# A change to a kernel

A Trainium2 kernel in raw Bass. Each change is traced through the code before it is run; then its result is given, and at the end why.

## The inputs

From the reference program:

~~~python
D_MODEL = 1024
BATCH = 1
SEQ = 512
DEPTH = 1
D_MIX = D_MODEL
HEAD_SIZE = 64
RWKV_DIM = D_MIX // 2
RWKV_HEADS = RWKV_DIM // HEAD_SIZE
POOL_DIM = D_MIX - RWKV_DIM
POOL_WINDOWS = (2, 4, 8, 16)
POOL_GROUPS = len(POOL_WINDOWS)
POOL_GROUP_DIM = POOL_DIM // POOL_GROUPS
DECAY_LORA = max(32, int(round(1.8 * D_MODEL ** 0.5 / 32)) * 32)
AAA_LORA = max(32, int(round(1.8 * D_MODEL ** 0.5 / 32)) * 32)
GATE_LORA = max(32, int(round(0.6 * D_MODEL ** 0.8 / 32)) * 32)
N_DIR = 2
RWKV_IN = 3 * RWKV_DIM + N_DIR * DECAY_LORA + N_DIR * AAA_LORA + GATE_LORA
D_IN = RWKV_IN + POOL_DIM
RWKV_SPLITS = (RWKV_DIM, 2 * RWKV_DIM, 3 * RWKV_DIM,
               3 * RWKV_DIM + N_DIR * DECAY_LORA,
               3 * RWKV_DIM + N_DIR * DECAY_LORA + N_DIR * AAA_LORA)
GN_EPS = 64e-5
RMS_EPS = 1e-5
N_KEYS = 128
N_EXPERTS = N_KEYS * N_KEYS
PEER_HEADS = 8
PEER_TOPK = 16
PEER_QDIM = 256
PEER_KHALF = PEER_QDIM // 2
PEER_BLOCK = 128
CHUNK = 64
N_PREV_CHUNKS = 8
def setup_inputs(seed=0):
    out = dict(first_inputs(seed))
    for name, value in second_inputs(seed + 1).items():
        if name != "x":
            out[name + "_2"] = value
    return out
def setup_inputs(seed=0):
    import zlib
    import numpy as np
    out = dict(_drawn_inputs(seed))
    spreads = {}
    factors = {'k_k': 3.299,
     'ln_x_w': 3.224,
     'ln_x_b': 3.119,
     'n1_g_2': 5.155,
     'n2_g_2': 5.327,
     'rel_bias_2': 4.732,
     'n3_g_2': 7.283,
     'nf_g_2': 2.781}
    for name, (base, spread) in spreads.items():
        noise = np.random.default_rng([zlib.crc32(name.encode()), seed]).standard_normal(out[name].shape)
        drawn = base * np.exp(spread * noise) if base else spread * noise
        out[name] = __import__('jax').numpy.asarray(drawn.astype(out[name].dtype))
    for name, factor in factors.items():
        out[name] = (out[name] * factor).astype(out[name].dtype)
    return out
~~~

## The kernel

This version passes the check below. Parts that the changes do not touch are left out, as marked.

~~~python
import numpy as np
from contextlib import ExitStack
import concourse.bass as bass
from concourse import mybir
F32 = mybir.dt.float32
F32R = mybir.dt.float32r
U32 = mybir.dt.uint32
ALU = mybir.AluOpType
ACT = mybir.ActivationFunctionType
AX = mybir.AxisListType
P = 128
T = 512
TT = T // P
# ... lines 14 to 47 left out
CONSTS = [("ident", 128), ("ones", 128), ("heads", 128), ("swap", 128),
# ... lines 49 to 56 left out
class Signals:
    being_cleared = frozenset()
    def __init__(self, nc, ctx):
        self.nc, self.used = nc, []
        ctx.callback(self.close)
    def __call__(self, name):
        free = next(n for n in self.nc.free_semaphores if n not in Signals.being_cleared)
        self.used.append(self.nc.alloc_semaphore(name, num=free))
        return self.used[-1]
    def close(self):
        Signals.being_cleared = frozenset(sem.num for sem in self.used)
        self.nc.clear_and_free_semaphores(self.used)
# ... lines 69 to 74 left out
    def wait(self, back=0):
# ... lines 76 to 79 left out
def hold(eng, sem, value, pace):
    eng.wait_ge(sem, value)
    eng.sem_inc(pace, 1)
def bcast(ap, axis, n):
    dims = [list(x) for x in ap.ap]
# ... lines 85 to 93 left out
class Norm:
    def __init__(self, nc, ctx, tag, x, weight, ones, eps, normed=None, sq=None, arrive=(), width=T, rstd=None):
        def sb(name, *dims):
            return ctx.enter_context(nc.sbuf_tensor(f"{tag}_{name}", [P, *dims], F32))
# ... lines 98 to 123 left out
def gemm(nc, tag, w, kt, operands, nblocks, evacuation, norm=None, early=None, following=None, width=T, slots=SLOT, weights=None):
    with ExitStack() as ctx:
        signal = Signals(nc, ctx)
        if weights:
            raw, w_hi, w_lo = weights
# ... lines 129 to 137 left out
        ev.out, ev.done, ev.free, ev.own, ev.half, ev.split = out, signal(f"{tag}_products"), signal(f"{tag}_banks_free"), signal(
            f"{tag}_own"), signal(f"{tag}_half"), signal(f"{tag}_split")
# ... lines 140 to 151 left out
        if norm:
            total = ctx.enter_context(nc.psum_tensor(f"{tag}_total", [P, T], F32))[:, 0:width]
# ... lines 154 to 175 left out
        def part(high):
# ... lines 177 to 185 left out
            for q, piece in enumerate(pieces):
# ... lines 187 to 193 left out
        def _(sp):
            def first():
                arrive = list(zip(norm.arrive, x_in)) if norm else []
                for q, piece in enumerate(pieces):
# ... lines 198 to 200 left out
                if not pieces:
                    sp.sem_inc(w_in[0], 16)
                for n in range(1, slots):
                    if n == 1 and early and early.second:
                        sp.sem_inc(w_in[1], 16)
# ... lines 206 to 217 left out
        def _(pe):
# ... lines 219 to 242 left out
            for b in range(RING):
                products(0, b, True)
                if norm and b == 1:
# ... lines 246 to 248 left out
                    nc.tensor.matmul(total[:, :], norm.ones, norm.sq[:, 0], start=True, stop=True).then_inc(summed, 1)
# ... lines 250 to 258 left out
        def _(act):
# ... lines 260 to 281 left out
            def start():
                act.sem_inc(ev.free, RING)
                if not pieces:
                    act.sem_inc(rounded, 1)
# ... lines 286 to 294 left out
            def first_turn():
# ... lines 296 to 300 left out
                nc.scalar.activation(norm.rstd[:, :], total[:, :], ACT.Sqrt, bias=norm.epst[:, 0:1],
# ... lines 302 to 313 left out
        def _(dve):
# ... lines 315 to 336 left out
            def start():
                if norm:
                    nc.vector.memset(norm.epst[:, :], norm.eps).then_inc(scaled, 1)
                if not pieces:
                    dve.sem_inc(parted, 1)
# ... lines 342 to 475 left out
def ffn_out_and_norm(nc, w, raw, a_hi, a_lo, x, scale, weight, consts, eps, store, early, unit):
    with ExitStack() as ctx:
        signal = Signals(nc, ctx)
        def sb(name, *shape, dt=F32):
            return ctx.enter_context(nc.sbuf_tensor(name, [P, *shape], dt))
# ... lines 481 to 485 left out
        total = ctx.enter_context(nc.psum_tensor("nf_total", [P, TT, T], F32))
# ... lines 487 to 500 left out
        half = [slice(0, T // 2), slice(T // 2, T)]
# ... lines 502 to 516 left out
        def _(pe):
            one = consts("ones")[:, 0:1]
            def first_blocks(h):
                pe.wait_ge(summed, tail - 1)
                for t in tiles[h]:
                    nc.tensor.matmul(total[:, t, 0:1], acc[:, tile(t)], one, start=True, stop=False)
            def last_block(h):
                pe.wait_ge(squared, tail + h + 1)
                for t in tiles[h]:
                    mm = nc.tensor.matmul(total[:, t, 0:1], sq[:, tail % 2, tile(t)], one, start=False, stop=True)
                mm.then_inc(totals, 1)
            def spread_out(h):
                pe.wait_ge(free, tail - 1 + h)
                pe.wait_ge(inverted, h + 1)
                for t in tiles[h]:
                    column = bcast(rstd[:, t:t + 1], 1, P)[:, :, 0]
                    mm = nc.tensor.matmul(out[:, spread_bank[h], tile(t)], column, consts("ident"), start=True, stop=True)
# ... lines 534 to 574 left out
        def _(act):
# ... lines 576 to 578 left out
            for q, piece in enumerate(pieces):
# ... lines 580 to 591 left out
            for h in range(2):
# ... lines 593 to 595 left out
                nc.scalar.activation(root[:, tiles[h].start:tiles[h].stop], total[:, tiles[h].start:tiles[h].stop, 0], ACT.Sqrt,
                                     bias=epst[:, 0:1], scale=1.0 / D).then_inc(rooted, 1)
        @block.vector
        def _(dve):
# ... lines 600 to 618 left out
            for q, piece in enumerate(pieces):
# ... lines 620 to 679 left out
def front(nc, io, x, x_in, const_sb, consts, vec, ar, bk, v, w_end, saved):
    gate_dram, bonus_dram, pool_dram = (s.rearrange("p (a t) -> p a t", a=PAIRS) for s in saved)
    w, weight = io["w_in"], vec("norm1")
    with ExitStack() as ctx:
        signal = Signals(nc, ctx)
        def sb(name, *shape, dt=F32):
            return ctx.enter_context(nc.sbuf_tensor(name, [P, *shape], dt))
# ... lines 687 to 733 left out
        SHIFTS = {n: j for j, n in enumerate(n for n, b in enumerate(ORDER1) if b < B_POOL)}
# ... lines 735 to 744 left out
        def made(b):
            return SHIFTS[ORDER1.index(b)] + 1
# ... lines 747 to 754 left out
        two_users = list(TWO)
# ... lines 756 to 761 left out
        def _(sp):
            for q, piece in enumerate(pieces):
# ... lines 764 to 895 left out
        def _(act):
# ... lines 897 to 955 left out
            for q, piece in enumerate(pieces):
# ... lines 957 to 995 left out
        def _(dve):
# ... lines 997 to 1060 left out
            def sums(g):
# ... lines 1062 to 1065 left out
                dve.wait_ge(free, ORDER1.index(B_POOL + g) + 1)
# ... lines 1067 to 1076 left out
                for e, at in enumerate(ends):
                    o.add(a.tensor_tensor(dst[:, at], src[:, first + at.start:first + at.stop], edge[:, g, e], ALU.mult))
                o.wait()
                for e, at in enumerate(ends):
# ... lines 1081 to 1096 left out
            for q, piece in enumerate(pieces):
# ... lines 1098 to 1150 left out
class OutFirst:
    def __init__(self, nc, ctx, w, pool_src):
        def sb(name, *shape, dt=F32):
            return ctx.enter_context(nc.sbuf_tensor(name, [P, *shape], dt))
# ... lines 1155 to 1158 left out
        b, half = OUT_UNITS[u]
        return self.w[b * P:(b + 1) * P, half * PAIRS * P:(half + 1) * PAIRS * P].rearrange("p (k n) -> p k n", n=P)
def recurrence(nc, ar, bk, v, w_end, consts, o, line, lines, first):
    with ExitStack() as ctx:
        signal = Signals(nc, ctx)
        def sb(name, *shape):
            return ctx.enter_context(nc.sbuf_tensor(name, [P, 2, *shape, HEAD], F32))
# ... lines 1166 to 1232 left out
        def _(gp):
# ... lines 1234 to 1256 left out
            def add_identity(c):
                for d in both:
# ... lines 1259 to 1261 left out
                    for h, own in enumerate(halves):
# ... lines 1263 to 1274 left out
        def _(pe):
# ... lines 1276 to 1283 left out
            tiles = [(p, h, own, halves[1 - h]) for p in range(PAIRS) for h, own in enumerate(halves)]
            for i in TURNS:
# ... lines 1286 to 1391 left out
                if inside(n):
                    for d in both:
                        scalar("N", c, d)
                        for p in range(PAIRS):
                            for b in both:
                                for h, own in enumerate(halves):
# ... lines 1398 to 1528 left out
class Lead:
    def __init__(self, nc, w, weight):
# ... lines 1531 to 1535 left out
        self.hi, self.lo = (at(f"h2_{n}", QUERY_AT + (3 * SLOT * P + j * T) * KD * 4, KD, T, dt=F32R) for j, n in enumerate(("hi", "lo")))
# ... lines 1537 to 1542 left out
def mixer_out(nc, o, x, lnw, lnb, consts, saved_in, gate, bonus, sel, first, free_rows, hi, lo, lead):
    with ExitStack() as ctx:
        signal = Signals(nc, ctx)
# ... lines 1546 to 1551 left out
        rounded, parted, used, free = map(signal, ("w_out_rounded", "w_out_parted", "w_out_used", "w_out_evacuated"))
# ... lines 1553 to 1560 left out
        unit_of = {unit: u for u, unit in enumerate(OUT_UNITS)}
# ... lines 1562 to 1581 left out
        def _(pe):
# ... lines 1583 to 1599 left out
            def products(b, half, begin, last):
# ... lines 1601 to 1613 left out
                mm.then_inc(used, 1)
# ... lines 1615 to 1635 left out
        def _(act):
            def high(u):
                s = u % OUT_RING
                act.wait_ge(w_in[s], 16 * (u // OUT_RING))
                act.wait_ge(used, u - OUT_RING + 1)
# ... lines 1641 to 1684 left out
        def _(dve):
# ... lines 1686 to 1713 left out
            def evacuate(b):
                dve.wait_ge(used, unit_of[b, 0] + 1)
# ... lines 1716 to 1741 left out
            def sum_squares(k):
                if k:
                    dve.wait_ge(x_squared, k + 1)
                    if k >= 2:
                        dve.wait_ge(x_summed, k - 1)
                    total = lead.squares[:, 0]
                    a.tensor_tensor(total, total, lead.squares[:, 1 + k % 2], ALU.add).then_inc(x_summed, 1)
            for b in range(6):
                low(b + 8)
                evacuate(b)
                if b:
                    low_h(b - 1)
                    sum_squares(b - 1)
            low(14)
            low(15)
            low_h(5)
            sum_squares(5)
            for n in range(SLOT):
                dve.wait_ge(query_rounded, n + 1)
                a.tensor_tensor(lead.w_parts[:, n, 1], lead.raw[:, n], lead.w_parts[:, n, 0].bitcast(F32), ALU.subtract)
            evacuate(6)
            low_h(6)
            sum_squares(6)
            evacuate(7)
SLOTS_IN_GROUP = 1
GROUPS = 8
ROUND = SLOTS_IN_GROUP * GROUPS
ROUNDS = SLOTS // ROUND
ID_SLOTS = 16
PIECES = 8
N_QUERY = 2 * PH
HEAD_GROUPS = tuple(slice(h, h + 1) for h in range(PH))
HEAD_HALVES = (slice(0, PH // 2), slice(PH // 2, PH))
RAW, PARTS = 2, 3
BETWEEN = (GROUPS // 2 - 1, GROUPS - 1)
# ... lines 1777 to 1782 stand in the diff
FIRST_AT = {**{first + piece: (0, piece, HEAD_GROUPS[g], g) for g, first in GROUP_FROM.items() for piece in range(PIECES)},
            **{SECOND_FROM + 8 * n // 3: (1, n % PIECES, HEAD_HALVES[n // PIECES], len(HEAD_GROUPS) + n // PIECES) for n in range(2 * PIECES)}}
EARLY_UNTIL = {"spare": JOINED - 1, "second": JOINED - 1, "third": JOINED - 1, "h2": JOINED - 1, "query8": 24, "query12": 54}
LATE_PLACES = ("late0", "late1", "late3", "late4", "spare", "late5", "late6", "h2")
def places():
    place, freed_by, last = [], [], {}
    for at in range(SLOTS):
        if at < JOINED:
            free = [name for name, until in EARLY_UNTIL.items() if at <= until]
            name = min(free, key=lambda name: last.get(name, -1))
        else:
            name = LATE_PLACES[at % GROUPS]
        place.append(name)
        freed_by.append(last.get(name))
        last[name] = at
    return place, freed_by
PLACE_OF, FREED_BY = places()
LAST_IN = {name: max(at for at in range(SLOTS) if PLACE_OF[at] == name) for name in EARLY_UNTIL}
BACK_TURN, BACK_ADD, BACK_SQUARE, BACK_SUM, BACK_ROOT, BACK_SCALE = 1, 3, 3, 4, 5, 6
NEXT_SQUARE, NEXT_SUM, NEXT_ROOT, NEXT_INVERT = 7, 8, 9, 10
THIRD_AT = {(0, 1): 0, (1, 0): 1, (1, 1): 2, (2, 1): 3, (3, 0): 4, (3, 1): 5, (4, 1): 6, (5, 0): 7, (5, 1): 8, (6, 1): 9,
            (7, 0): 10, (7, 1): 11, (8, 1): 12, (9, 0): 13, (9, 1): 14, (10, 1): 15}
SCORE_LAST = 11
LAST_AT = {(12, 1): 0, (13, 1): 1, (14, 1): 2, (15, 1): 3}
LAST_TICK = {2 + 4 * (piece - 4): (piece,) for piece in range(4, 2 * PIECES)}
HALF = T // 2
TICK_TURN, TICK_ADD, TICK_SQUARE, TICK_SUM, TICK_ROOT, TICK_SCALE = 1, 4, 5, 8, 10, 12
TICK_EXPS = (8, 40)
TICK_NEXT = {"split": 14, "square": 15, "low": 17, "sum": 19, "root": 21, "invert": 23}
LATE_NEXT = {"split": 76, "square": 77, "low": 79, "sum": 81, "root": 83, "invert": 85}
UNITS_OF = [(0, n, 0, KD) for n in range(2 * KF)] + [(1, n, k, min(KD, KF - k)) for n in range(KD) for k in range(0, KF, KD)]
N_UNITS, N_BLOCKS = len(UNITS_OF), 2 * KF + KD
UNITS1 = [(half, *unit) for half in range(2) for unit in UNITS_OF]
# ... lines 1816 to 1820 left out
UNIT_AT = {tick: (j,) for j, tick in enumerate(UNIT_TICK)}
HIGH_AT = {tick - 3: (j,) for j, tick in enumerate(UNIT_TICK)}
LOW_AT = {tick - 2: (j,) for j, tick in enumerate(UNIT_TICK)}
LAST_UNIT = [j for j, (_, table, _, first, count) in enumerate(UNITS1) if first + count == (KF if table else KD)]
TAKE_AT = {UNIT_TICK[j] + 2: (n,) for n, j in enumerate(LAST_UNIT) if j < IN_TILES and UNIT_TICK[j] + 2 < 2 * SLOTS}
SILU_AT = {UNIT_TICK[2 * m] + 2: (m,) for m in range(KF)}
TAKEN_LATE = [n for n in range(N_BLOCKS) if (n,) not in TAKE_AT.values()]
def experts(nc, lead, x, weight, keys, consts, uv_tab, norm_after, ffn_in, ffn_out, ffn_weight, next_w, kept):
    with ExitStack() as ctx:
        signal = Signals(nc, ctx)
        def sb(name, *shape, dt=F32):
            return ctx.enter_context(nc.sbuf_tensor(name, [P, *shape], dt))
        f_rstd = sb("ffn_rstd", T)
        with ExitStack() as routing:
            def of(name, *shape, dt=F32):
                return routing.enter_context(nc.sbuf_tensor(name, [P, *shape], dt))
# ... lines 1837 to 1840 left out
            cand, uv_third = cands[:, 0], cands[:, 1].rearrange("p h a b -> p (h a b)").rearrange("p (a d) -> p a d", a=2)
            val, ixf, ix = of("key_vals", PH, 2, TOPK), of("key_idxf", PH, 2, TOPK), of("key_idx", PH, 2, TOPK, dt=U32)
            part, partf, pick = of("cand_part", 2, PH, TOPK, dt=U32), of("cand_partf", 2, PH, TOPK), of("pick", 2, PH, TOPK)
            sc, pos, e = of("cand_vals", PH, TOPK), of("cand_pos", PH, TOPK, dt=U32), of("gate_e", PH, TOPK)
            flat = of("flat_idx", SLOTS)
            h_tok = of("h_tok", TT, D)
        f_x_hi, f_x_lo = sb("ffn_half_x_hi", KD, HALF, dt=F32R), sb("ffn_half_x_lo", KD, HALF, dt=F32R)
        f_hi, f_lo = sb("ffn_half_w_hi", PARTS, KD, P, dt=F32R), sb("ffn_half_w_lo", PARTS, KD, P, dt=F32R)
        a_rest = [sb(f"ffn_half_a_{n}_rest", KF - 2, HALF, dt=F32R) for n in ("hi", "lo")]
        f_silu, f_product = sb("ffn_half_silu", 2, HALF), sb("ffn_half_product", 2, HALF)
        a_first = [sb(f"ffn_half_a_{n}", 2, HALF, dt=F32R) for n in ("hi", "lo")]
        sb("h_tok_rest", 2, D)
        h2 = sb("h2", KD, T)
        a_hi, a_lo = ([a_first[j][:, k] for k in range(2)] + [a_rest[j][:, k] for k in range(KF - 2)] for j in range(2))
        rstd, epst, f_eps = f_rstd, sb("wq_eps", 1), sb("ffn_half_eps", 1)
        ssum, rsum = sb("gate_sum", PH), sb("gate_rsum", PH)
        idx = sb("expert_idx", TT, SLOTS, dt=U32)
        gate = sb("expert_gate", TT, SLOTS)
        uv_spare = sb("uv_spare", 2, D)
        assert nc.sbuf_base == QUERY_AT
        raw, w_parts, hi, lo, source = lead.raw, lead.w_parts, lead.hi, lead.lo, lead.source
        w_hi, w_lo = w_parts[:, :, 0], w_parts[:, :, 1]
        uv_late = sb("uv_rows", GROUPS - 1, 2, D)
        h2_rows = h2[:, 4:8].rearrange("p (a k) t -> p a (k t)", a=2)
        place = {"spare": uv_spare[:, :, :], "second": uv_second[:, :, :], "third": uv_third, "h2": h2_rows,
                 **{f"query{n}": qT[:, n:n + 4].rearrange("p (a k) t -> p a (k t)", a=2) for n in (8, 12)},
                 **{f"late{j}": uv_late[:, j] for j in (0, 1, 3, 4, 5, 6)}}
        uv = [place[name] for name in LATE_PLACES]
        u, v = [rows[:, 0] for rows in uv], [rows[:, 1] for rows in uv]
        ids = sb("expert_ids", 2, ID_SLOTS, dt=U32)
        dot, act_, scale_ = sb("expert_dots", ROUND), sb("expert_acts", ROUND), sb("expert_weights", ROUND)
        zero = sb("zero_weights", P)
        f_raw = [rows[:, j].rearrange("p (k n) -> p k n", n=P) for rows in (uv_late[:, 2], uv[0]) for j in range(2)]
# ... lines 1874 to 1879 stand in the diff
        w_in = [signal(f"wq_weights{b}") for b in range(SLOT)]
        rounded, parted, x_rounded, x_parted, done, free = map(signal, (
            "wq_rounded", "wq_parted", "wq_x_rounded", "wq_x_parted", "wq_products", "wq_evacuated"))
        squared, added, summed, rooted, scaled, h2_made, h_turned, h_taken, h2_weighted = map(signal, (
            "wq_squared", "wq_added", "wq_norm_summed", "wq_rooted", "wq_scaled", "h2_made", "h_turned", "h_taken", "h2_weighted"))
        keys_in = [signal(f"keys_in{j}") for j in range(4)]
        scored0, copied0, scored, copied, routed, shifted, exped, own = map(signal, (
            "first_scores", "first_copied", "scores_ready", "scores_copied", "tile_routed", "gate_shifted",
            "gate_exped", "route_own"))
        uv_in = [signal(f"uv_rows_in{b}") for b in range(GROUPS)]
# ... lines 1890 to 1895 stand in the diff
        f_x_rounded, f_x_parted, f_squared, f_summed, f_rooted, f_inverted = map(signal, (
            "ffn_half_x_rounded", "ffn_half_x_parted", "ffn_half_squared", "ffn_half_summed", "ffn_half_rooted", "ffn_half_inverted"))
        f_rounded, f_parted, f_used, f_free, f_silu_made, f_own = map(signal, (
            "ffn_half_rounded", "ffn_half_parted", "ffn_half_used", "ffn_half_evacuated",
            "ffn_half_silu", "ffn_half_own"))
        following.signals(signal, "experts")
        block = ctx.enter_context(nc.Block())
        def gemm_bank(n):
            if n == 2:
                return total[:, 1, 1]
            if n == 3:
                return scores[:, 12:16].rearrange("p a n -> p (a n)")
            return total[:, 0 if n < 2 else 1, n % 2]
        def turn_bank(k):
            return scores[:, 8 + 4 * (k % 2):12 + 4 * (k % 2)].rearrange("p a n -> p (a n)")
        def rows_of(t, at):
            return place[PLACE_OF[at]] if t == 0 else uv[at % GROUPS]
        def unit_source(j):
            _, table, block, first, count = UNITS1[j]
            rows = (ffn_in, ffn_out)[table][block * P:(block + 1) * P, first * P:(first + count) * P]
            return rows.rearrange("p (k n) -> p k n", n=P)
        def ffn_bank(n):
            if n >= N_BLOCKS and n % 4 >= 2:
                return total[:, 0, n % 2, 0:HALF]
            return scores[:, 8 + 4 * (n % 2):10 + 4 * (n % 2)].rearrange("p a n -> p (a n)")
        def bank_free(n):
            return n - (1 if n < N_BLOCKS + 2 else 3)
        def tile(t):
            return slice(t * P, (t + 1) * P)
        @block.sync
        def _(sp):
            for n in range(SLOT, N_QUERY):
                if n >= 2 * SLOT:
# ... lines 1929 to 1934 left out
            for j in range(len(UNITS1)):
                if j == IN_TILES + RAW:
                    sp.wait_ge(used, GROUPS + T - GROUPS + 1)
# ... lines 1938 to 1943 left out
        def _(pool):
            hold(pool, scaled, 2, pace_p)
            for k in range(KD):
                hold(pool, h2_weighted, k + 1, pace_p)
                nc.gpsimd.tensor_tensor(h2[:, k], h2[:, k], rstd[:, :], ALU.mult).then_inc(h2_made, 1)
# ... lines 1949 to 1951 left out
            for n in range(SLOTS // ID_SLOTS):
                for g, heads in enumerate(HEAD_GROUPS):
# ... lines 1954 to 1957 left out
                for k in range(ID_SLOTS):
                    at = n * ID_SLOTS + k
                    if PLACE_OF[at] == "h2" and FREED_BY[at] is None:
                        hold(pool, h_turned, KD, pace_p)
                    if at == JOINED:
                        hold(pool, done, N_QUERY, pace_p)
                    before = max(at - GROUPS if at == JOINED + GROUPS - 1 else -1, -1 if FREED_BY[at] is None else FREED_BY[at])
                    if before >= 0:
                        hold(pool, used, GROUPS + before + 1, pace_p)
                    nc.gpsimd.indirect_dma_start(
                        out=rows_of(0, at).rearrange("p a d -> p (a d)"), out_offset=None, in_=uv_tab,
                        in_offset=bass.IndirectOffsetOnAxis(ap=ids[:, n % 2, k:k + 1], axis=0)
                    ).then_inc(uv_in[at % GROUPS], 16)
            with pool.Fori(2, 2 * TT) as ht:
                hold(pool, routed, ht + len(HEAD_GROUPS), pace_p)
                with pool.Fori(0, turns) as r:
                    for b in range(halves):
# ... lines 1975 to 1978 left out
                        for k in range(per_half):
                            hold(pool, used, n * per_half + k + 1, pace_p)
                            first = k % GROUPS * SLOTS_IN_GROUP
                            for j in range(SLOTS_IN_GROUP):
# ... lines 1983 to 1986 left out
                                ).then_inc(uv_in[k % GROUPS], 16)
            following.split(nc, pool)
        @block.tensor
        def _(pe):
            def products(n, first=0, end=KD):
# ... lines 1992 to 1996 left out
                for k in range(first, end):
                    if n == 0 and k == NORM_AT:
                        pe.wait_ge(added, 1)
                        nc.tensor.matmul(total[:, 1, 0], consts("ones"), sq[:, 0], start=True, stop=True).then_inc(summed, 1)
# ... lines 2001 to 2005 left out
                if end == KD:
# ... lines 2007 to 2014 left out
            def turn_h(k):
                pe.wait_ge(h2_made, k + 1)
                if k >= 2:
                    pe.wait_ge(h_taken, k - 1)
                else:
                    pe.wait_ge(free, 4)
                for t in range(TT):
                    mm = nc.tensor.transpose(turn_bank(k)[:, tile(t)], h2[:, k, tile(t)], consts("ident"))
                mm.then_inc(h_turned, 1)
            def score(t):
                for j in range(2 * PH):
                    mm = nc.tensor.matmul(scores[:, j], qT[:, j, tile(t)], kT[:, j], start=True, stop=True)
                mm.then_inc(scored, 1)
            def add_zero(t, **flags):
                for half in range(2):
                    mm = nc.tensor.matmul(total[:, t % 2, half], zero[:, :], consts("reset"), **flags)
                return mm
            def sum_rounds(t, first, end):
                with pe.Fori(first, end) as r:
                    for b in range(GROUPS):
                        pe.wait_ge(diagonals, r * GROUPS + (t * SLOTS + b + 1))
                        pe.wait_ge(uv_in[b], (r + (t * ROUNDS + 1)) * 16)
                        for half in range(2):
                            mm = nc.tensor.matmul(total[:, t % 2, half], diag[:, b], v[b][:, half * T:(half + 1) * T],
                                                  start=False, stop=False)
                        mm.then_inc(used, 1)
            def turn_back(t):
                pe.wait_ge(tile_out, t + 1)
                if t:
                    pe.wait_ge(f_rooted, t)
                for k in range(KD):
                    mm = nc.tensor.transpose(scores[:, k], h_tok[:, t, k * P:(k + 1) * P], consts("ident"))
                mm.then_inc(back_turned, 1)
            def sum_back(t):
                pe.wait_ge(back_squared, t + 1)
# ... lines 2050 to 2056 stand in the diff
                for half in range(2):
                    mm = nc.tensor.matmul(total[:, t % 2, half], diag[:, b], rows_of(t, at)[:, 1, half * T:(half + 1) * T],
                                          start=False, stop=False)
                mm.then_inc(used, 1)
            def sum_next(t):
                pe.wait_ge(f_squared, t + 1)
                for k in range(KD):
                    mm = nc.tensor.matmul(scores[:, 4], consts("ones"), back_sq[:, k], start=(k == 0), stop=(k == KD - 1))
                mm.then_inc(f_summed, 1)
            def ffn_unit(j):
                half, table, block, first, count = UNITS1[j]
                n = half * N_BLOCKS + table * 2 * KF + block
                if j == 0:
                    pe.wait_ge(copied, TT - 1)
                pe.wait_ge(f_parted, j + 1)
                if first == 0 and n >= 2:
                    pe.wait_ge(f_free, bank_free(n))
                blocks = KF if table else KD
                for k in range(first, first + count):
                    if table:
                        if block == 0:
                            pe.wait_ge(f_own, 3 * (half * KF + k) + 3)
                        x_high, x_low = a_hi[k], a_lo[k]
                    else:
                        if block == 0:
                            pe.wait_ge(f_x_parted, 2 * KD * half + k + 1)
                        x_high, x_low = f_x_hi[:, k], f_x_lo[:, k]
                    high, low = f_hi[:, j % PARTS, k - first], f_lo[:, j % PARTS, k - first]
                    nc.tensor.matmul(ffn_bank(n), high, x_high, start=(k == 0), stop=False)
                    nc.tensor.matmul(ffn_bank(n), high, x_low, start=False, stop=False)
                    mm = nc.tensor.matmul(ffn_bank(n), low, x_high, start=False, stop=(k == blocks - 1))
                mm.then_inc(f_used, 1)
            def at_slot(at):
                if at == 0:
# ... lines 2091 to 2114 left out
            for c, chunk in enumerate(CHUNKS):
# ... lines 2116 to 2122 left out
            for t in range(TT):
# ... lines 2124 to 2131 left out
                if t == 0:
                    for at in range(JOINED - LAG, SLOTS):
# ... lines 2134 to 2173 left out
        def _(act):
# ... lines 2175 to 2191 left out
            def gelu(t, first, n):
                with act.Fori(0, n) as i:
                    for b in range(GROUPS):
                        g = i * GROUPS + (t * SLOTS + first * GROUPS + b)
# ... lines 2196 to 2199 left out
                        nc.scalar.activation(scale_[:, at], act_[:, at], ACT.Copy,
                                             scale=gate[:, :, :].rearrange("p t s -> p (t s)")[:, DS(g, 1)]).then_inc(weights, 1)
                        act.wait_ge(weights, g + 1)
                        nc.scalar.activation(diag[:, b], consts("ident"), ACT.Copy, scale=scale_[:, at]).then_inc(diagonals, 1)
            def gelu_slot(t, at):
                b, g = at % GROUPS, t * SLOTS + at
# ... lines 2206 to 2209 left out
                nc.scalar.activation(scale_[:, col], act_[:, col], ACT.Copy, scale=gate[:, t, at:at + 1]).then_inc(weights, 1)
                act.wait_ge(weights, g + 1)
                nc.scalar.activation(diag[:, b], consts("ident"), ACT.Copy, scale=scale_[:, col]).then_inc(diagonals, 1)
# ... lines 2213 to 2231 left out
            def store(t):
                act.wait_ge(tile_done, t + 1)
                nc.scalar.copy(h_tok[:, t].rearrange("p (b d) -> p b d", b=2), total[:, t % 2]).then_inc(tile_out, 1)
# ... lines 2235 to 2245 left out
            for k in range(KD):
                if k == 2:
                    act.wait_ge(scaled, 1)
                    act.wait_ge(summed, 1)
                    nc.scalar.activation(rstd[:, :], total[:, 1, 0], ACT.Sqrt, bias=epst[:, 0:1], scale=1.0 / D).then_inc(rooted, 1)
                nc.scalar.activation(h2[:, k], x[:, k], ACT.Copy, scale=weight[:, k:k + 1]).then_inc(h2_weighted, 1)
            act.sem_inc(used, GROUPS)
# ... lines 2253 to 2300 left out
            for t in range(2, TT):
                for at in range(SLOTS):
                    gelu_slot(t, at)
                    if t == 2 and at in TICK_EXPS:
                        half = TICK_EXPS.index(at)
# ... lines 2306 to 2347 left out
        def _(dve):
# ... lines 2349 to 2359 left out
            def route(t, piece, heads, turn):
# ... lines 2361 to 2408 left out
                elif piece == 6:
                    a.tensor_scalar(part[:, 0, heads], pos[:, heads], 4, None, ALU.logical_shift_right)
                    step(a.tensor_scalar(part[:, 1, heads], pos[:, heads], 15, None, ALU.bitwise_and))
                    step(a.tensor_copy(partf[:, :, heads], part[:, :, heads]))
                    slot = bcast(bcast(consts("slot"), 1, TOPK), 1, len(some))
                    for p, hot in hots:
                        ins = a.tensor_tensor(hot[:, heads], bcast(partf[:, p, heads], 3, TOPK), slot, ALU.is_equal)
                    step(ins)
                else:
                    for p, hot in hots:
                        ins = a.tensor_tensor(hot[:, heads], hot[:, heads], bcast(ixf[:, heads, p, :], 2, TOPK), ALU.mult)
                    step(ins)
                    for p, hot in hots:
                        ins = a.tensor_reduce(pick[:, p, heads], hot[:, heads], AX.X, ALU.add)
                    dve.wait_ge(exped, turn + 1)
                    step(a.tensor_reduce(ssum[:, heads], e[:, heads], AX.X, ALU.add))
                    a.reciprocal(rsum[:, heads], ssum[:, heads])
                    step(a.scalar_tensor_tensor(out=flat[:, slots], in0=pick[:, 0, heads].rearrange("p a b -> p (a b)"), scalar=float(N_KEYS),
                                                in1=pick[:, 1, heads].rearrange("p a b -> p (a b)"), op0=ALU.mult, op1=ALU.add))
                    a.tensor_copy(idx[:, t, slots], flat[:, slots])
                    step(a.tensor_tensor(gate[:, t, slots].rearrange("p (h k) -> p h k", k=TOPK), e[:, heads],
                                         bcast(rsum[:, heads], 2, TOPK), ALU.mult))
                    assert n[0] == per, n
                    dve.sem_inc(routed, 1)
                assert n[0] == (1, 2, 4, 6, 7, 9, 12, 16)[piece], (piece, n)
            def dot_round(r, t, between):
                for b in range(GROUPS):
                    dve.wait_ge(uv_in[b], (r + 1) * 16)
                    a.tensor_tensor_reduce(out=u[b], in0=u[b], in1=h_tok[:, t], scale=1.0, scalar=0.0,
                                           op0=ALU.mult, op1=ALU.add, accum_out=dot[:, b:b + 1]).then_inc(dots, 1)
                    if b in BETWEEN:
                        between(r % ROUNDS, BETWEEN.index(b))
            def dot_slot(t, at):
                b, rows = at % GROUPS, rows_of(t, at)[:, 0]
# ... lines 2443 to 2448 stand in the diff
                dve.wait_ge(f_x_rounded, count + 1)
                a.scalar_tensor_tensor(out=f_x_lo[:, k, cols], in0=x[:, k, of], scalar=ffn_weight[:, k:k + 1],
                                       in1=f_x_hi[:, k, cols].bitcast(F32), op0=ALU.mult, op1=ALU.subtract).then_inc(f_x_parted, 1)
            def invert_next(t):
                dve.wait_ge(f_rooted, t + 1)
                a.reciprocal(f_rstd[:, tile(t)], f_rstd[:, tile(t)]).then_inc(f_inverted, 1)
                dve.wait_ge(f_inverted, t + 1)
            def low_unit(j):
                count = UNITS1[j][4]
                dve.wait_ge(f_rounded, j + 1)
                some = slice(0, count)
                a.tensor_tensor(f_lo[:, j % PARTS, some], f_raw[PLACE[j]][:, some], f_hi[:, j % PARTS, some].bitcast(F32),
                                ALU.subtract).then_inc(f_parted, 1)
            def take_ffn(n):
                half, of = divmod(n, N_BLOCKS)
                cols = slice(half * HALF, (half + 1) * HALF)
                dve.wait_ge(f_used, LAST_UNIT[n] + 1)
                if of >= 2 * KF:
                    k = of - 2 * KF
                    a.scalar_tensor_tensor(out=x[:, k, cols], in0=ffn_bank(n), scalar=0.5, in1=x[:, k, cols],
                                           op0=ALU.mult, op1=ALU.add).then_inc(f_free, 1)
                    return
                k = of // 2
                m = half * KF + k
                if of % 2 == 0:
                    a.tensor_tensor(f_silu[:, m % 2], ffn_bank(n), f_rstd[:, cols], ALU.mult).then_inc(f_free, 1)
                else:
                    product = f_product[:, m % 2]
                    dve.wait_ge(f_silu_made, m + 1)
                    a.tensor_tensor(product, ffn_bank(n), f_silu[:, m % 2], ALU.mult).then_inc(f_free, 1)
                    dve.wait_ge(f_free, n + 1)
                    a.tensor_tensor(product, product, f_rstd[:, cols], ALU.mult).then_inc(f_own, 1)
                    dve.wait_ge(f_own, 3 * m + 1)
                    a.tensor_copy(a_hi[k], product).then_inc(f_own, 1)
# ... lines 2483 to 2498 left out
            dve.sem_inc(routed, 1)
# ... lines 2500 to 2505 left out
            a.reciprocal(rstd[:, :], rstd[:, :]).then_inc(scaled, 1)
            dve.wait_ge(scaled, 2)
            def take_block(n):
                dve.wait_ge(done, n + 1)
                if n + SLOT < N_QUERY:
                    low(n + SLOT)
                if n in (8, 12):
                    dve.wait_ge(used, GROUPS + LAST_IN[f"query{n}"] + 1)
                evacuate(n)
            for n in range(SLOT):
                dve.wait_ge(done, n + 1)
                evacuate(n)
                low(n + SLOT)
            for piece in range(5):
                route(0, piece, HEAD_GROUPS[0], 0)
            take_block(2)
            for piece in range(5, PIECES):
                route(0, piece, HEAD_GROUPS[0], 0)
            for n in range(3, JOINED_FROM):
                if n == JOINED_FROM - 1:
                    a.memset(zero[:, :], 0.0).then_inc(zeroed, 1)
                take_block(n)
            dve.wait_ge(h_taken, KD)
            def between_second(r, part):
                if (r, part) in THIRD_AT:
                    half, piece = divmod(THIRD_AT[r, part], PIECES)
                    route(2, piece, HEAD_HALVES[half], len(HEAD_GROUPS) + 2 + half)
                if (r, part) in LAST_AT:
                    half, piece = divmod(LAST_AT[r, part], PIECES)
                    route(3, piece, HEAD_HALVES[half], len(HEAD_GROUPS) + 4 + half)
                if (r, part) == (BACK_ADD, 1):
                    add_back(0)
                if (r, part) == (BACK_SCALE, 0):
# ... lines 2539 to 2550 stand in the diff
                for at in range(SLOTS):
                    dot_slot(t, at)
                    if at == TICK_ADD:
                        add_back(t - 1)
                    if at == TICK_SCALE:
                        scale_back(t - 1)
                    if t == 2:
                        for piece in LAST_TICK.get(at, ()):
                            route(3, piece % PIECES, HEAD_HALVES[piece // PIECES], len(HEAD_GROUPS) + 4 + piece // PIECES)
                    ticks = TICK_NEXT if t == 2 else LATE_NEXT
                    if at == ticks["low"]:
                        for k in range(KD):
                            low_x_ffn(k, (0, 1) if t == 2 else (2,), k + (t - 2) * KD)
                    if at == ticks["invert"]:
                        invert_next(t - 1)
                    if unit := LOW_AT.get((t - 2) * SLOTS + at):
                        low_unit(*unit)
                    if block := TAKE_AT.get((t - 2) * SLOTS + at):
                        take_ffn(*block)
            late = list(TAKEN_LATE)
            low_unit(IN_TILES)
            while LAST_UNIT[late[0]] < IN_TILES:
                take_ffn(late.pop(0))
            low_unit(IN_TILES + 1)
            add_back(TT - 1)
            low_unit(IN_TILES + 2)
            low_unit(IN_TILES + 3)
            scale_back(TT - 1)
            low_unit(IN_TILES + 4)
            take_ffn(late.pop(0))
            low_unit(IN_TILES + 5)
            for k in range(KD):
                low_x_ffn(k, (3,), 2 * KD + k)
# ... lines 2584 to 2586 left out
            for j in range(IN_TILES + 7, 2 * N_UNITS):
# ... lines 2588 to 2591 left out
                for n, unit in enumerate(LAST_UNIT):
                    if n >= N_BLOCKS and unit == j - PARTS:
                        take_ffn(n)
            for n, unit in enumerate(LAST_UNIT):
# ... lines 2596 to 2599 left out
MADE2 = {b: n for n, b in enumerate(ORDER2)}
# ... lines 2601 to 2617 left out
def bank_table():
    s, t = {}, {}
    for n in range(N_IN2):
# ... lines 2621 to 2626 left out
        for j in INDEX_AT.get(n, ()):
            s["index", j] = len(s)
# ... lines 2629 to 2631 left out
def mixer_in(nc, w, x, weight, consts, pr, rope_tables, lines, early, following):
    S_USE, T_USE = bank_table()
    s_users = list(S_USE)
    with ExitStack() as ctx:
        signal = Signals(nc, ctx)
        def sb(name, *shape, dt=F32):
            return ctx.enter_context(nc.sbuf_tensor(f"mix_{name}", [P, *shape], dt))
# ... lines 2639 to 2644 left out
        a_hi, a_lo = a_parts = [nc.alloc_sbuf_tensor_at(f"oa_{half}", [P, PAIRS, T], F32R, offset=sq_at + j * PAIRS * T * 4)
                                for j, half in enumerate(("hi", "lo"))]
# ... lines 2647 to 2691 left out
        def _(sp):
            for q, piece in enumerate(pieces):
# ... lines 2694 to 2709 left out
        def _(pe):
            consumed = {"rope": swap_taken, "index": relus, "unit": biased}
# ... lines 2712 to 2745 left out
            def turn_block(n):
                pe.wait_ge(free, MADE2[TURNS_AT[n]] + 1)
                bank = t_free("turn", n)
                for t in range(TT):
                    mm = nc.tensor.transpose(bank[:, t * P:(t + 1) * P], pr[:, TURNS_AT[n], t * P:(t + 1) * P], consts("ident"))
                mm.then_inc(turned, 1)
            def turn_unit(u):
# ... lines 2753 to 2755 left out
                for j in range(t + 1):
                    mm = nc.tensor.transpose(bank[:, j * P:(j + 1) * P], prob[:, u % PROBS, j * P:(j + 1) * P], consts("ident"))
# ... lines 2758 to 2761 left out
            def index(j):
                t, h = INDEX_UNITS[j]
                rows = slice(HEAD * (h % 2), HEAD * (h % 2) + HEAD)
                pe.wait_ge(roped, 5)
                nc.tensor.matmul(s_free("index", j)[:, 0:keys_of(t)], pr[rows, C_QI + h // 2, t * P:(t + 1) * P],
                                 pr[rows, C_KI, 0:keys_of(t)], start=True, stop=True).then_inc(dots, 1)
# ... lines 2768 to 2793 left out
            def between(n):
# ... lines 2795 to 2800 left out
                for j in INDEX_AT.get(n, ()):
                    index(j)
# ... lines 2803 to 2812 left out
        def _(pool):
            pool.wait_ge(tab_in, 16)
            for j, b in enumerate(ROPES):
# ... lines 2816 to 2820 left out
        def _(act):
# ... lines 2822 to 2833 left out
            def relu_of(j):
# ... lines 2835 to 2838 left out
                nc.scalar.activation(relu[:, j % 4, 0:keys_of(t)], s_bank("index", j)[:, 0:keys_of(t)], ACT.Relu,
# ... lines 2840 to 2856 left out
            for q, piece in enumerate(pieces):
# ... lines 2858 to 2892 left out
        def _(dve):
# ... lines 2894 to 2967 left out
            for q, piece in enumerate(pieces):
# ... lines 2969 to 3032 left out
        signal = Signals(nc, ctx)
# ... lines 3034 to 3040 left out
def parts(nc, ctx, tag, blocks, width=T):
    return [ctx.enter_context(nc.sbuf_tensor(f"{tag}_{n}", [P, blocks, width], F32R)) for n in ("hi", "lo")]
def ahead_tensors(nc, ctx, tag, n):
    return [ctx.enter_context(nc.sbuf_tensor(f"{tag}_{name}", [P, n, P], dt)) for name, dt in (("w", F32), ("hi", F32R), ("lo", F32R))]
H3_AT, LATE_AT = 160224, 217664
def up_to(nc, ctx, name, address):
    assert nc.sbuf_base <= address and (address - nc.sbuf_base) % 4 == 0
    if nc.sbuf_base < address:
        ctx.enter_context(nc.sbuf_tensor(name, [P, (address - nc.sbuf_base) // 4], F32))
    assert nc.sbuf_base == address
class Ffn2First:
    def __init__(self, nc, w):
# ... lines 3053 to 3055 left out
        self.h = [at(f"ffn2_h_{n}", H3_AT + j * KD * block, KD, T) for j, n in enumerate(("hi", "lo"))]
        at_w = H3_AT + 2 * KD * block
        self.weights = at("ffn2_in_w", at_w, SLOT, KD, P, dt=F32), *(
            at(f"ffn2_in_w_{n}", at_w + (j + 1) * SLOT * unit, SLOT, KD, P) for j, n in enumerate(("hi", "lo")))
        self.end = at_w + 3 * SLOT * unit
        raw, w_hi, w_lo = self.weights
        self.ahead = Ahead(raw[:, 0], w_hi[:, 0], w_lo[:, 0], w, KD, second=raw[:, 1])
def swiglu_ffn(nc, tag, x, weight, consts, w_in, w_out, first, add_to, final):
    with ExitStack() as ctx:
# ... lines 3065 to 3070 left out
        with ExitStack() as inner:
            norm = Norm(nc, inner, f"{tag}_norm", x, weight, consts("ones"), RMS_EPS2, rstd=late[2])
            assert nc.sbuf_base <= H3_AT and first.end <= LATE_AT
            unit = Swiglu(*a, late[0], late[1], norm.rstd[:, :])
            gemm(nc, f"{tag}_in", w_in, KD, [Operand(*first.h, x, weight, KD - 1, add_to)], 2 * KF, unit, norm, first.ahead, ahead,
                 weights=first.weights)
        ffn_out_and_norm(nc, w_out, last_w, *a, x, 0.5, final[0], consts, RMS_EPS2, final[1], ahead, unit)
def build(nc, io):
# ... lines 3079 to 3084 left out
    with ExitStack() as whole:
        const_sb = whole.enter_context(nc.sbuf_tensor("const_sb", [P, N_CONST], F32))
        vec_sb = whole.enter_context(nc.sbuf_tensor("vec_sb", [P, N_VEC], F32))
        def consts(name):
            at, n = C_AT[name]
            return const_sb[:, at:at + n]
# ... lines 3091 to 3095 left out
        with ExitStack() as s1:
            ar = s1.enter_context(nc.sbuf_tensor("ar", [P, 2, 2, PAIRS, T], F32))
            lead = Lead(nc, io["peer_wq"], vec("norm2"))
            with ExitStack() as early:
# ... lines 3100 to 3109 left out
                y_parts = [nc.alloc_sbuf_tensor_at(f"y_{n}", [P, PAIRS, T], F32R, offset=bk_at + j * PAIRS * T * 4) for j, n in enumerate(("hi", "lo"))]
# ... lines 3111 to 3120 left out
        with ExitStack() as s3:
            def sb(name, shape, dt=F32):
                return s3.enter_context(nc.sbuf_tensor(name, shape, dt))
# ... lines 3124 to 3141 left out
def _shape_constants():
# ... lines 3143 to 3155 left out
    parts = {
        "ident": np.eye(P), "ones": np.ones((P, P)), "heads": same,
# ... lines 3158 to 3166 left out
    consts = np.concatenate([np.asarray(parts[k], np.float32) for k, _ in CONSTS], axis=1)
# ... lines 3168 to 3181 left out
        for half, sign in ((0, -1), (1, 1)):
# ... lines 3183 to 3196 left out
    consts, inv_counts, spread, rope = _shape_constants()
# ... lines 3198 to 3245 left out
~~~

## The check

Each version is built for the chip and then run in the instruction-level simulator with its race detector on. The run must end, and the outputs must be finite and agree with the reference within bounds. A version can fail by a data race, a semaphore race, a deadlock, NaN or inf, wrong values, a read of memory that it has not written, or a refusal by the build. The simulator fills memory that was never written with NaN and refuses most reads of bytes that still belong to an earlier tile.

## Change 1, to the kernel above

~~~diff
--- before.py
+++ after.py
@@ -1777,6 +1777,8 @@
 JOINED_FROM, LAG = 5, 2
 CHUNKS = [(n, k, k + width) for n in range(JOINED_FROM, N_QUERY) for width in ((1,) if n < 12 else (2,)) for k in range(0, KD, width)]
 JOINED = len(CHUNKS)
+DOUBLE_FROM = next(c for c, (_, first, end) in enumerate(CHUNKS) if end - first > 1)
+VECTOR_SLOTS = list(range(24, DOUBLE_FROM, 4)) + list(range(DOUBLE_FROM + 1, JOINED, 3))
 BLOCK_END = {c: n for c, (n, _, end) in enumerate(CHUNKS) if end == KD}
 GROUP_FROM = {1: 0, 2: 11, 3: 27, 4: 43, 5: 59, 6: 67, 7: 75}
 SECOND_FROM = 86
@@ -1874,6 +1876,7 @@
         following = Ahead(f_rstd[:, 0:HALF].rearrange("p (k n) -> p k n", n=P), *kept, next_w, 1)
         diag = h2[:, 0:2].rearrange("p k t -> p (k t)").rearrange("p (b n) -> p b n", b=ROUND)
         back_sq = h2[:, 2:4].rearrange("p k t -> p (k t)").rearrange("p (k n) -> p k n", k=KD)
+        vector_sum = h2[:, 2:4].rearrange("p k t -> p (k t)")
         sq = lead.squares
         scores = ctx.enter_context(nc.psum_tensor("score_out", [P, 2 * PH, N_KEYS], F32))
         total = ctx.enter_context(nc.psum_tensor("expert_total", [P, 2, 2, T], F32))
@@ -1890,6 +1893,7 @@
         dots, gelus, weights, diagonals, used, ids_out, tile_done, tile_out, zeroed, pace_p = map(signal, (
             "dots_ready", "gelus_ready", "weights_ready", "diagonals_ready", "rows_used", "ids_laid_out",
             "tile_summed", "tile_stored", "zero_ready", "pace_pool"))
+        vector_summed = signal("vector_summed")
         back_turned, back_added, back_squared, back_summed, back_rooted, back_scaled = map(signal, (
             "back_turned", "back_added", "back_squared", "back_summed", "back_rooted", "back_scaled"))
         f_in = [signal(f"ffn_half_weights{b}") for b in range(2 * RAW)]
@@ -2050,7 +2054,16 @@
                 for k in range(KD):
                     mm = nc.tensor.matmul(scores[:, 0], consts("ones"), back_sq[:, k], start=(k == 0), stop=(k == KD - 1))
                 mm.then_inc(back_summed, 1)
+            def pass_slot(i):
+                pe.wait_ge(vector_summed, i + 2)
+                pe.wait_ge(used, GROUPS + VECTOR_SLOTS[i])
+                pe.sem_inc(used, 1)
+                if i == len(VECTOR_SLOTS) - 1:
+                    for half in range(2):
+                        nc.tensor.matmul(total[:, 0, half], consts("ident"), vector_sum[:, half * T:(half + 1) * T], start=False, stop=False)
             def sum_slot(t, at):
+                if t == 0 and at in VECTOR_SLOTS:
+                    return pass_slot(VECTOR_SLOTS.index(at))
                 b = at % GROUPS
                 pe.wait_ge(diagonals, t * SLOTS + at + 1)
                 pe.wait_ge(uv_in[b], (t * ROUNDS + at // GROUPS + 1) * 16)
@@ -2443,6 +2456,12 @@
                 dve.wait_ge(uv_in[b], (t * ROUNDS + at // GROUPS + 1) * 16)
                 a.tensor_tensor_reduce(out=rows, in0=rows, in1=h_tok[:, t], scale=1.0, scalar=0.0,
                                        op0=ALU.mult, op1=ALU.add, accum_out=dot[:, b:b + 1]).then_inc(dots, 1)
+            def sum_on_vector(i):
+                at = VECTOR_SLOTS[i]
+                dve.wait_ge(weights, at + 1)
+                dve.wait_ge(vector_summed, i + 1)
+                a.scalar_tensor_tensor(out=vector_sum, in0=rows_of(0, at)[:, 1], scalar=scale_[:, at % GROUPS:at % GROUPS + 1],
+                                       in1=vector_sum, op0=ALU.mult, op1=ALU.add).then_inc(vector_summed, 1)
             def low_x_ffn(k, tiles, count):
                 cols = slice(tiles[0] % 2 * P, (tiles[-1] % 2 + 1) * P)
                 of = slice(tiles[0] * P, (tiles[-1] + 1) * P)
@@ -2539,12 +2558,15 @@
                     scale_back(0)
                 if (r, part) == (NEXT_INVERT, 0):
                     invert_next(0)
+            a.memset(vector_sum, 0.0).then_inc(vector_summed, 1)
             for at in range(SLOTS):
                 dot_slot(0, at)
                 if at in BLOCK_END:
                     take_block(BLOCK_END[at])
                 if at in FIRST_AT:
                     route(*FIRST_AT[at])
+                if at in VECTOR_SLOTS:
+                    sum_on_vector(VECTOR_SLOTS.index(at))
             for r in range(ROUNDS):
                 dot_round(ROUNDS + r, 1, between_second)
             for t in range(2, TT):
~~~

### Trace

1. Hunks in the order of the diff.
 - Constants: `DOUBLE_FROM` and `VECTOR_SLOTS`.
 - `vector_sum`: a view of `h2[:, 2:4]`, the bytes that `back_sq` also views.
 - One more semaphore, `vector_summed`.
 - PE: `pass_slot(i)` replaces the row matmuls of a listed slot at t == 0. It touches `vector_summed`, `used`, `total[:, 0, half]` and `vector_sum`.
 - DVE: `sum_on_vector(i)` reads the v row and a column of `scale_`, waits on `weights`, and updates `vector_sum`.
 - DVE main: a memset before the slot loop, and the call at the end of a slot's turn.

2. Constants. `CHUNKS` takes n = 5..11 at width 1, 8 each, so 56 chunks, then n = 12..15 at width 2, 4 each, so 16. `JOINED` = 72 and `DOUBLE_FROM` = 56. `VECTOR_SLOTS` = 24, 28, ..., 52 (8 slots) and 57, 60, 63, 66, 69 (5 slots), 13 in all. All are below 72, so `rows_of(0, at)` is an early place. The PE loop after the chunks starts at `JOINED - LAG` = 70. Slot 69 is therefore the last one handled inside the chunks.

3. Shapes and legality. `h2[:, 2:4]` is 2 × 512 = 1024 fp32 per partition, which equals D. A row pair such as `qT[:, n:n + 4]` rearranged to `p a (k t)` is [P, 2, 1024], so `[:, 1]` is [P, 1024]. `uv_third` has `(a d)` with a=2, and `h2_rows` is also [P, 2, 1024]. The pointer scalar is [P, 1] fp32. All SBUF operands start at partition 0, so the Trainium skill's warning about two inputs in different quadrants does not apply. `out` equals `in1` exactly, element by element, with no shifted overlap. On PE, `consts("ident")` and each 512-column half are fp32, with one bank per matmul.

4. Do the memset's bytes have a late reader? `h2[:, k]` is written by ACT, multiplied by Pool (`h2_made`), and transposed by PE after `pe.wait_ge(h2_made, k + 1)`. The DVE runs `dve.wait_ge(h_taken, KD)` before the memset. A taken bank follows its transposes, so the eight reads are over. The landing place "h2" is `h2[:, 4:8]` and `diag` is `h2[:, 0:2]`, both disjoint from 2:4. `back_sq` is written for tile 0 only on the way back, after the tile sum.

5. Counts of `vector_summed`. The memset gives 1. Update i waits for i + 1 and raises it to i + 2: i=0 waits 1 and gives 2, i=6 waits 7 and gives 8, i=12 waits 13 and gives 14. PE waits for i + 2, so 2, 8 and 14. Each wait has one possible set of increments, since all come from DVE and each is held by its predecessor. The in-place read-after-write is covered by the same wait.

6. Counts of `used`. ACT puts in 8. Slots 0..23 add 24 on matmul completion, giving 32. At slot 24 `pass_slot(0)` waits for 8 + 24 = 32 and then increments to 33. A Pool wait for slot 24 is `GROUPS + before + 1` = 33. At slot 57 the wait is 65 and the result 66; at slot 69 it is 77 and then 78. Could a sequencer increment overtake unfinished matmuls, as the Trainium skill's PSUM page warns? The wait on `GROUPS + VECTOR_SLOTS[i]` demands that every earlier slot's completion increment has arrived, which closes it. The total stays 128 for tile 0, so the later Fori waits are unmoved.

7. Row release. The refill of a vector slot's place waits on `used` for at least `GROUPS` + at + 1, the count after that slot's increment. That increment follows PE's wait on `vector_summed`, which fires when the DVE read of row v completes. The u half was used by the in-place dot; `sum_on_vector` needs `weights`, which derives from that dot. PE no longer waits on `uv_in[b]` there, but DVE's `dot_slot` did, and the chain through `vector_summed` carries it. Two loads sharing one `uv_in` semaphore are thus still ordered.

8. Can ACT overwrite `scale_` too early? Slot 32 rewrites the column read for slot 24. DVE ran sum(28), which waited for sum(24), before issuing dot(32), and ACT's slot 32 depends on dot(32). For 57 and 65, sum(60) stands between them. For 69 and 77 no later vector sum stands between. The old kernel had to keep slot 77's `diag` write behind PE's use of slot 69, and the printed lines put no `used` wait between the `scale_` write and the `diag` write. Any such guard is therefore ahead of the `scale_` write, and `used` for slot 69 now includes the vector sum. The exact wait is in lines 2206 to 2209, left out. VectorE's strict FIFO, as the Trainium skill states it, also puts sum(69) ahead of dot(77).

9. `diag` of a vector slot is still written but not read. Is a wait count lost? Slot 25 on PE waits for `diagonals` ≥ 26, which counts slot 24's increment too, so the counts stay exact. The next write of that diag block is on ACT itself, whose queue is strict FIFO. For slots 24 to 32 it is also behind PE's later waits through row refills. This leaves a small doubt for slot 69 to 77, again a same-engine write pair.

10. Is there a cycle? DVE at slot 24 issues dot(24), then any block or route, and then waits for `weights` 25. ACT needs `dots` 25, already issued. PE at slot 24 waits for `vector_summed` 2. PE trails by `LAG` = 2, so it meets slot 24 around chunk 26.
 - At 31 DVE runs `take_block(8)`, waiting on `used` for `LAST_IN["query8"]` ≤ 24. Vector sum 24 is already issued, so PE can pass.
 - `take_block(12)` at chunk 59 needs query12's last slot, ≤ 54; sums 24..52 are behind DVE by then, and 57 is too.
 - At 63 the block end coincides with a vector slot. The block's `done` is PE chunk 63, whose earlier sums reach about 60 or 61, already issued on DVE. `sum_on_vector` comes after `take_block`, so ACT's rounding may stand on either side of its gelu.
 - After chunk 56 four places remain. DMA 61 needs a slot of about 57, which PE reaches at chunk 59, and sum(57) was issued before dot(58).
 - Could ACT wait, ahead of gelu(at), for something DVE does after the sum at that slot? The routing and block work of a slot is issued before the sum. ACT's own ordering is in lines 2253 to 2300, left out, so this is not fully closed.

11. Final addition. At i=12 the two matmuls use `start=False, stop=False` on `total[:, 0, half]`, the bank that the neighbouring tile 0 row matmuls accumulate into, so the has-written bits are set and they add. They carry no increment, but slot 70's matmul follows on PE and, per the Trainium skill, matmuls complete in program order. `vector_sum` is final at 14. Its later overwrite by `back_sq` lies behind `tile_done`. `gemm_bank(n)` for n ≥ 4 uses `total[:, 1, n % 2]`, so no bank is shared.

12. Values. Each listed slot contributes scale × v once, on DVE; the other slots contribute through `diag`. The sum starts from the memset zero. Rounding differs only at the level of fp32. Space does not grow, and one semaphore is added.

13. Weighing: no certain fault was found. The riskiest new access is DVE's read of `scale_` and of row v. It is closed by `pe.wait_ge(vector_summed, i + 2)` ahead of `pe.sem_inc(used, 1)`. The remaining risk is a new DVE-on-ACT wait against ACT's unseen order, then the slot 69 to 77 reuse. The forecast is a pass.

Verdict before the run: it passes the check (chance of passing: 80 in 100).

### Result

The version passed the check.

## Why change 1 passed

A near version failed with a semaphore race:

~~~text
SemaphoreRace: PE (I-7930) increments semaphore 154:rows_used from 32 to 33 and is not ordered after Pool (I-6745)'s wait for it >= 30, which can be met by PE (I-7909) (incremented it to 30) and also by this update: on hardware the wait may pass after either.
~~~

From that version to this one:

~~~diff
--- before.py
+++ after.py
@@ -2057,4 +2057,5 @@
             def pass_slot(i):
                 pe.wait_ge(vector_summed, i + 2)
+                pe.wait_ge(used, GROUPS + VECTOR_SLOTS[i])
                 pe.sem_inc(used, 1)
                 if i == len(VECTOR_SLOTS) - 1:
~~~

The weakest place is the new bare increment `pe.sem_inc(used, 1)` in `pass_slot`. Every other `used` increment on PE in these slots rides on a matmul, as `mm.then_inc(used, 1)`, and fires when that matmul completes. Pool refills a landing place after `hold(pool, used, GROUPS + before + 1, pace_p)`, so the count must mean that all slots up to `before` are finished.

The Trainium skill's PSUM page says that a sequencer instruction waits only for earlier instructions to be dispatched. The increment for slot 24 could thus arrive while matmuls of slots 21 to 23 still run. `pe.wait_ge(vector_summed, i + 2)` does not help, because it shows that VectorE has finished its sum, not that the matmuls of slots 21 to 23 have finished.

The line that holds is `pe.wait_ge(used, GROUPS + VECTOR_SLOTS[i])`. For slot 24 it asks for 8 + 24 = 32, so every earlier increment has arrived before 33 is made.

The near version lacks only that line. Its message names the increment from 32 to 33, which is slot 24, against Pool's wait for 30 = 8 + 21 + 1, a wait for slot 21's release. The deciding rule is that an increment which a `>=` wait did not count, and by which that wait could also be met, must be ordered after the wait or after the increments that the wait counted; the message's update was ordered after neither. With the line, the bare increment follows the one that made 30.

On a chip. No chip run of this version is shown, and a pass in the simulator leaves that open.

The trace in hindsight. The forecast was right. Step 6 decided it: it asked whether a sequencer increment could overtake unfinished matmuls and closed it with the `used` wait, and its values 32 to 33, 65 to 66 and 77 to 78 recount correctly. Step 13 ranked the `scale_` and row reads as riskiest and named the `vector_summed` wait; the near version had that wait and still raced. Step 8's guard for slots 69 to 77 and step 10's order on ACT rested on left-out lines. Step 11's claim that the overwrite by `back_sq` lies behind `tile_done` did too. The pass settles these doubts for the simulator: it met neither a race nor a deadlock there.

To carry over. When a bare engine `sem_inc` stands in for increments attached to matmuls on a counting semaphore, check that it is ordered after each wait that it could meet, or after the increments that the wait counted. A wait on the same engine for that semaphore to hold every earlier increment gives this; a wait on another engine's semaphore gives it only if it implies one of those orders, and the wait on `vector_summed` did not.
